# A change to a kernel

A Trainium2 kernel in raw Bass. Each change is traced through the code before it is run; then its result is given, and at the end why.

## The inputs

From the reference program:

~~~python
D_MODEL = 1024
BATCH = 1
SEQ = 512
DEPTH = 2
CHUNK = 64
LEFT_CHUNKS = 8
BAND_CHUNKS = LEFT_CHUNKS + 1
BAND_LEN = BAND_CHUNKS * CHUNK
HEAD_DIM = 64
MIX_A_WIDTH = D_MODEL // 2
MIX_B_WIDTH = D_MODEL - MIX_A_WIDTH
A_HEADS = MIX_A_WIDTH // HEAD_DIM
MAX_REL = 2 * CHUNK
SSM_GROUP = 16
SSM_GROUPS = MIX_B_WIDTH // SSM_GROUP
SSM_STATE = 64
DT_MIN = 1e-3
DT_MAX = 1e-1
C_WIDTH = D_MODEL
C_HEADS = C_WIDTH // HEAD_DIM
SB_BLOCK = 128
D_FF = -(-8 * D_MODEL // (3 * 256)) * 256
DEEPNORM_ALPHA = (2 * DEPTH) ** 0.25
DEEPNORM_BETA = (8 * DEPTH) ** -0.25
LN_EPS = 1e-5
N_EVEN = (DEPTH + 1) // 2
N_ODD = DEPTH // 2
EVEN_IN = 3 * MIX_A_WIDTH + MIX_B_WIDTH
ODD_IN = 3 * C_WIDTH
kernel_name = "hybrid_chunkattn_s5_stickbreak_deepnorm"
~~~

The reference program's inputs, by name, type and shape:

~~~text
x: float32 [1, 512, 1024]
even_w_in: float32 [1, 1024, 2048]
even_rel_bias: float32 [1, 8, 257]
ssm_lambda_re: float32 [1, 32, 64]
ssm_lambda_im: float32 [1, 32, 64]
ssm_b_re: float32 [1, 32, 64, 16]
ssm_b_im: float32 [1, 32, 64, 16]
ssm_c_re: float32 [1, 32, 16, 64]
ssm_c_im: float32 [1, 32, 16, 64]
ssm_d: float32 [1, 32, 16]
ssm_log_dt: float32 [1, 32]
ssm_glu_w: float32 [1, 512, 512]
ssm_glu_b: float32 [1, 512]
even_w_out: float32 [1, 1024, 1024]
odd_w_in: float32 [1, 1024, 3072]
odd_w_out: float32 [1, 1024, 1024]
ffn_w1: float32 [2, 1024, 2816]
ffn_w3: float32 [2, 1024, 2816]
ffn_w2: float32 [2, 2816, 1024]
ln_mix_g: float32 [2, 1024]
ln_mix_b: float32 [2, 1024]
ln_ffn_g: float32 [2, 1024]
ln_ffn_b: float32 [2, 1024]
~~~

## The kernel

This version passes the check below. Parts that the changes do not touch are left out, as marked.

~~~python
import math
from contextlib import ExitStack
import numpy as np
import concourse.bass as bass
from concourse import mybir
P = 128
D = 1024
S = 512
KT = D // P
NT = S // P
DFF = 2816
FT = DFF // P
WA = 512
AT = WA // P
HD = 64
A_HEADS = WA // HD
C_HEADS = D // HD
CHUNK = 64
MAX_REL = 2 * CHUNK
NREL = 2 * MAX_REL + 1
G, GI, PS = 32, 16, 64
PAIRS = G // 2
GQ = G // AT
PQ = PAIRS // AT
L = P // GI
NC = S // L
ALPHA = 4.0 ** 0.25
EPS = 1e-5
QSCALE = HD ** -0.5
MASKED = 1e30
WB = 1024
RAW = 3
WS = 5
TAIL = 4
LAST_TAIL = 5
PLAIN = 2
# ... lines 37 to 50 stand in the diff
F32R = mybir.dt.float32r
AX = mybir.AxisListType
TWO_PI_1 = 6.28125
TWO_PI_2 = math.floor((2 * math.pi - TWO_PI_1) * 2 ** 20) / 2 ** 20
TWO_PI_3 = float(np.float32(2 * math.pi - TWO_PI_1 - TWO_PI_2))
ROUNDER = 1.5 * 2.0 ** 23
PI_BELOW = 3.1415925
HEAD_PAIRS = C_HEADS // 2
PIECE = (((3, 0),), ((2, 0), (0, 384)), ((1, 0),))
PIECE_W = (512, 512, 256)
PIECES = 3 * HEAD_PAIRS
def build(nc, x, even_w_in, rel, lam_re, lam_im, b_re, b_im, c_re, c_im, d_skip, log_dt, glu_w, glu_b,
          even_w_out, odd_w_in, odd_w_out, w1, w3, w2, ln_mix_g, ln_mix_b, ln_ffn_g, ln_ffn_b, out):
    loads, load_of, users = [], [], []
    def block_of(src):
        users.append([len(load_of)])
        load_of.append(len(loads))
        loads.append(src)
    def feature_tile(w, c0):
        block_of(w[:, c0:c0 + P].rearrange("(k p) n -> p k n", p=P))
    def tiles_of(w, r0, c0, cols, n):
        return w[r0:r0 + n * P, c0:c0 + cols].rearrange("(k p) n -> p k n", p=P)
    def row_tiles(w, r0, c0, cols):
        block_of(tiles_of(w, r0, c0, cols, WB // cols))
    ewi, ewo = even_w_in[0], even_w_out[0]
    owi, owo = odd_w_in[0], odd_w_out[0]
    for m in range(AT):
        feature_tile(ewi, 3 * WA + m * P)
    for b in range(4):
        row_tiles(ewi, b * 2 * P, 2 * WA, WA)
    for m in range(AT):
        feature_tile(ewi, m * P)
        feature_tile(ewi, WA + m * P)
    GLU = len(load_of)
    for b in range(2):
        block_of(glu_w[0][:, b * 256:(b + 1) * 256].rearrange("(k p) n -> p k n", p=P))
# ... lines 87 to 95 left out
    P1, P4, P2, P5, P6, P7, P3 = range(7)
    HALF0, HALF1, FULL = "half 0", "half 1", "full"
    BATCHES = JOINED // 2
    G_ORDER = [16, 17] + list(range(2 * JOINED, FREE_TILES)) + list(range(18, FT))
    G_PLAIN = len(G_ORDER)
    TAILS = (TAIL, LAST_TAIL)
    def unit_of(name):
# ... lines 103 to 107 left out
        return (P1, P2, P3, P4, P5, P6, P7)[int(name[0]) - 1], int(name[2:])
# ... lines 109 to 111 left out
    GS = 7 * BATCHES
    SUMS = ("3t", "1t", "2t", "4t"), ("1s", "3s", "N", "L")
    def ffn_blocks(layer):
# ... lines 115 to 123 left out
        for kind, part in UNITS[layer]:
# ... lines 125 to 130 left out
            elif kind == P1:
                row_tiles(w2[layer], 2 * part * P, 0, S)
            elif kind == P3:
                row_tiles(w2[layer], (JOINED + 2 * part) * P, S, S)
            elif kind in (P2, P4):
                if part not in lower_left:
                    lower_left[part] = len(loads)
                    loads.append(tiles_of(w2[layer], (JOINED + 2 * part) * P, 0, S, 2))
# ... lines 139 to 166 left out
    def landed(b):
        return w_landed[load_of[b] % RAW], 16 * (load_of[b] // RAW + 1)
# ... lines 169 to 172 left out
    def out_block(layer, kind, b):
        return out_first(layer) + UNITS[layer].index((kind, b))
# ... lines 175 to 181 left out
    def t_sum_upto(layer, name):
        return 4 * BATCHES * layer + sums_listed(layer, SUMS[0]).index(name) + 1
    def g_sum_upto(layer, name):
        return 4 * BATCHES * layer + sums_listed(layer, SUMS[1]).index(name) + 1
    def read_at(layer, p):
        return UNITS[layer].index((p, BATCHES - 1)) + READ_BEHIND[p]
    def read_before(layer, u):
        return [p for p in READS if read_at(layer, p) == u]
    def read_upto(layer, p):
        in_order = sorted(READS, key=lambda other: read_at(layer, other))
        return 2 * (len(READS) * layer + in_order.index(p) + 1)
    def half_slot(layer, s):
        return (2 * slot(FFN[layer] + PLAIN_BLOCKS) + s) % HALVES
    READS = (P1, P5, P6, P7)
    READ_BEHIND = {P1: 3, P5: WS, P6: WS, P7: WS}
    def turn_of(i, p):
        if p == P4:
            return 7 * (i + 1) - (i == SEVENS - 1)
        return 0 if (i, p) == (0, P1) else 7 * i + p - 1
    def products_upto(layer, i, p):
        return layer * PRODUCTS + turn_of(i, p) + 1
    SUM_ORDER = (P5, P7, P6, P3)
    SUM_BANK = {P5: 6, P6: 7}
    LOWER_ORDER = (P5, P6)
    PLAIN_ORDER = sorted(((i, p) for i in range(SEVENS) for p in (P1, P2, P4, P7, P3)), key=lambda ip: turn_of(*ip))
    ROUND_ORDER = sorted(((i, p) for i in range(SEVENS) for p in range(7)), key=lambda ip: turn_of(*ip))
    def sums_upto(layer, i, p):
        return 4 * (layer * SEVENS + i) + SUM_ORDER.index(p) + 1
    def sum_lowers_upto(layer, i, p):
        return 2 * (layer * SEVENS + i) + LOWER_ORDER.index(p) + 1
    def plain_lowers_upto(layer, i, p):
        return 5 * layer * SEVENS + PLAIN_ORDER.index((i, p)) + 1
    def pair_block(layer, i, row):
        return FFN[layer] + PLAIN_BLOCKS + 2 * i + row
    def tile_of(i, row):
        return PLAIN + (i + 1) // 2 * 2 + row
    ctx = ExitStack()
    with ctx:
        base = 16512
        fence = ctx.enter_context(nc.sbuf_tensor("fence", [P, (229344 - base) // 4], F32))
        at = [base]
        def put(name, shape, dt=F32, off=None):
            o = at[0] if off is None else off
            t = nc.alloc_sbuf_tensor_at(name, shape, dt, offset=o)
            size = (4 * int(np.prod(shape[1:])) + 31) // 32 * 32
            if off is None:
                at[0] += size
            return t, o + size
        def fixed(name, shape, dt=F32):
            return put(name, shape, dt)[0]
        raw = fixed("raw", [P, RAW, WB])
        whi = fixed("whi", [P, WS, WB], F32R)
        wlo = fixed("wlo", [P, WS, WB], F32R)
        x_region = at[0]
# ... lines 236 to 244 stand in the diff
        glo = fixed("glo", [P, FT, S], F32R)
        lnp = fixed("lnp", [P, 2, D])
        g_full, _ = put("g_full", [P, FT, S], F32, g_region + 4 * FT * S)
        gsh, o = put("gsh", [P, 2 * JOINED, 2 * P], F32R, g_region)
        gsl, o = put("gsl", [P, 2 * JOINED, 2 * P], F32R, o)
        assert o <= g_region + 4 * S * FREE_TILES
        thi, o = put("thi", [P, 4, KT // 2, 2 * P], F32R, g_region)
        t_full, _ = put("t_full", [P, 4, KT // 2, 2 * P], F32, o)
        tlo, o = put("tlo", [P, 4, KT // 2, 2 * P], F32R, o)
        assert o <= g_region + 4 * S * FREE_TILES
        kept_sums, o = put("kept_sums", [P, 2, 4, 2 * P], F32, g_region + 4 * S * (FT - 4))
        assert o <= g_region + 4 * S * FT
        whi_half, wlo_half = (w[:].rearrange("p s (h n) -> p (s h) n", h=2) for w in (whi, wlo))
        raw_half = raw[:].rearrange("p s (h n) -> p s h n", h=2)
        arena_end = at[0]
        ident = fixed("ident", [P, P])
        sg = fixed("sg", [P, 2, S])
        gt = fixed("gt", [P, 2, S])
        stats = fixed("stats", [P, NT, 2, 6])
        mv = fixed("mv", [P, NT, 2])
        lns = fixed("lns", [P, NT, 4])
        glub = fixed("glub", [P, AT])
        sm = fixed("sm", [P, 2, 4, 4])
        dd = fixed("dd", [P, AT, GI])
        same = fixed("same", [P, PS])
        m8 = fixed("m8", [P, PAIRS])
        half_pi = fixed("half_pi", [P, 1])
        newest = gt[:, 0, :]
        assert at[0] <= 229344
        e = [arena]
        def even(name, shape, dt=F32):
            t, e[0] = put(name, shape, dt, e[0])
            assert e[0] <= arena_end, (name, e[0] - arena_end)
            return t
        pt = even("pt", [P, 2, NT, S])
# ... lines 280 to 313 left out
        y8, _ = put("y8", [P, L, GQ // 2 * GI], F32, e[0])
        uP = even("uP", [P, L, NC])
        kept, _ = put("kept", [P, S], F32, e[0])
        bnr = even("bnr", [P, PAIRS, GI])
        bni = even("bni", [P, PAIRS, GI])
        t4 = [sg[:, i // 2, (i % 2) * 256:(i % 2 + 1) * 256] for i in range(4)]
        pl, o = put("pl", [PAIRS, 24, P], F32, g_region)
        reltab, o = put("reltab", [A_HEADS, NREL], F32, o)
        relext, o = put("relext", [A_HEADS, 5 * P], F32, o)
        dt2, o = put("dt2", [PAIRS, 2], F32, o)
        assert o <= g_region + 2 * 4 * AT * S
        cdr, o = put("cdr", [P, AT, 2, PS], F32, g_region + 2 * 4 * AT * S)
        cdi, o = put("cdi", [P, AT, 2, PS], F32, o)
        ramp, o = put("ramp", [PAIRS, PAIRS * NC], F32R, o)
        turn_hi, o = put("turn_hi", [PAIRS, 2, P], F32R, o)
        turn_lo, o = put("turn_lo", [PAIRS, 2, P], F32R, o)
        steps, o = put("steps", [PAIRS, PAIRS * NC], F32, o)
        whole, o = put("whole", [P, PAIRS * NC], F32, o)
        count_up, o = put("count_up", [PAIRS, NC], F32, o)
        assert o <= g_region + 4 * (4 * AT * S + 2 * S + 2 * S)
        yhi, o = put("yhi", [P, AT, S], F32R, y_split)
        ylo, o = put("ylo", [P, AT, S], F32R, win_at)
        assert o <= win_at + 4 * 4 * PQ * P
        ohi, o = put("ohi", [P, KT // 2, S], F32R, g_region)
        olo, o = put("olo", [P, KT // 2, S], F32R, o)
        oqk_hi, o = put("oqk_hi", [P, 2, 2, S], F32R, o)
        oqk_lo, o = put("oqk_lo", [P, 2, 2, S], F32R, o)
        ov, o = put("ov", [P, NT, D], F32, o)
        keep, o = put("keep", [P, 2, 2 * S], F32, o)
        wq, o = put("wq", [P, 2, 2 * S], F32, o)
        wT, o = put("wT", [P, 2, NT, S], F32, o)
        assert o <= g_region + 2 * 4 * FT * S, o - g_region
        ps = ctx.enter_context(nc.psum_tensor("ps", [P, 8, S], F32))
# ... lines 347 to 353 left out
        w_hi, w_lo, w_used = sem("w_hi"), sem("w_lo"), sem("w_used")
# ... lines 355 to 387 left out
        joint_hi, joint_lo, g_sum, t_sum, part_read = (
            sem(n) for n in ("joint_hi", "joint_lo", "g_sum", "t_sum", "part_read"))
        t_landed = [sem(f"t_landed{b}") for b in range(BATCHES)]
# ... lines 391 to 430 left out
        def run_ends(runs):
            return [m for m, _, end in runs if end == KT]
# ... lines 433 to 446 left out
        def oqk_ends(n):
            return [m for m, _, end in oqk_runs(n) if end == KT]
        MAG_, AR_, AI_, F_, E_, _, TH8_, TURN8_ = range(8)
# ... lines 450 to 452 left out
        def turned_at(n, t):
            return 0 if n == 0 and t == 3 else 2 * t * S
        def piece_cols(t, w):
            return t[:, 0:2 * w].rearrange("p (h x) -> p h x", h=2)
        def z_of(n):
            return ps[:, 2 * (n % 2):2 * (n % 2) + 2, 0:PIECE_W[n % 3]]
        def segments_upto(n):
            return sum(2 * len(PIECE[i % 3]) for i in range(n))
        def turned_out_by(n):
            return (wt_act, n // 3 + 1) if n % 3 == 1 else (wt_dve, n // 3 * 2 + (1 if n % 3 == 0 else 2))
        def qk_bank(n):
            return 7 - n % 2
        def raw_of(b):
            if b < AT:
                return raw[:, raw_slot(b), :].rearrange("p (k g i) -> p k i g", k=KT, i=GI)
            return raw[:, raw_slot(b), :]
        def by_channel(w):
            return w.rearrange("p (k i g) -> p k i g", k=KT, i=GI)
        def p2p3(i):
            return ps[:, 2 * (i % 2), :]
        def p5p7(i):
            return ps[:, 2 * (i % 2) + 1, :]
        def p1p6(i):
            return ps[:, 4 + i % 2, :]
        def rows_of(i, row):
            if row == 0:
                return p2p3(i)
            return p5p7(i).rearrange("p (h n) -> p h n", h=2)[:, ::-1]
        def gates_of(row):
            return sg[:, row, :] if row == 0 else sg[:, row, :].rearrange("p (h n) -> p h n", h=2)
        def kept_of(i, part, parts=1):
            return kept_sums[:, i % 2, part:part + parts, :].rearrange("p h n -> p (h n)")
        def own_sum(p):
            return gt[:, p == P3, :]
        def raw_part(b, part):
# ... lines 488 to 494 stand in the diff
            if kind in (P5, P6, P7, P4):
                return pair_sum(kind, b).rearrange("p k n -> p (k n)")
            return raw_of(out_first(layer) + u)
        def g_part(kind, b):
            if kind == P5:
                return gt[:, b % 2, :].rearrange("p (k n) -> p k n", k=2)
            k0 = 2 * b + (JOINED if kind in (P2, P4) else 0)
            return g_full[:, k0:k0 + 2, 2 * P * (kind in (P7, P4)):2 * P * (kind in (P7, P4)) + 2 * P]
        def joint_part(t, layer, kind, b):
            e = 2 * JOINT[layer].index((kind, b)) % (2 * JOINED)
            return t[:, e:e + 2, :]
        def out_banks(kind):
            return {P1: (5, 7), P6: (5, 7), P7: (5, 7), P5: (1, 3), P3: (1, 3), P4: (4, 6), P2: (0, 2)}[kind]
        block = ctx.enter_context(nc.Block())
        @block.sync
        def _(sp_):
            eng = nc.sync
            issued = [0]
            def weights_upto(n):
                while issued[0] < len(loads) and users[issued[0]][0] < n:
                    r = issued[0]
                    b = users[r][0]
                    last = users[r - RAW][-1] if r >= RAW else -1
                    if last >= 0 and not paired(last):
                        sp_.wait_ge(w_lo, ordinary(last + 1))
                        for layer in range(2):
                            if out_first(layer) <= last < out_end(layer):
                                kind, part = UNITS[layer][last - out_first(layer)]
                                if kind == P1:
                                    sp_.wait_ge(t_sum, t_sum_upto(layer, f"2t{part}"))
                                if kind in (P2, P4):
                                    sp_.wait_ge(t_sum, t_sum_upto(layer, f"4t{part}"))
                    if last >= 0 and paired(last):
                        layer = passed(last)
                        i, row = divmod(last - FFN[layer] - PLAIN_BLOCKS, 2)
                        sp_.wait_ge(w_sum, sums_upto(layer, i, SUM_ORDER[-1]))
                        sp_.wait_ge(plain_lo, plain_lowers_upto(layer, i, P4 if row else P2))
                    src = loads[r]
                    dst = raw[:, r % RAW, :].rearrange("p (k n) -> p k n", k=src.shape[1])
                    eng.dma_start(dst, src).then_inc(w_landed[r % RAW], 16)
                    issued[0] += 1
                    for layer in range(2):
                        if out_first(layer) <= b < out_end(layer):
                            kind, part = UNITS[layer][b - out_first(layer)]
                            if kind == P1:
                                load_right(layer, part)
            def load_right(layer, b):
                sp_.wait_ge(half_used, products_upto(layer, SEVENS - 1, P1 if b < 2 else P3))
                for k0, store in ((JOINED + 2 * b, t3), (2 * b, t1)):
                    eng.dma_start(store[:, 2 * b:2 * b + 2, :], tiles_of(w2[layer], k0 * P, S, S, 2)).then_inc(t_landed[b], 16)
            xt = x[0].rearrange("(t p) d -> t p d", p=P)
            eng.dma_start(pl[:, 7, :], lam_re[0].rearrange("(a b) p -> a (b p)", b=2)).then_inc(lam_landed, 16)
            eng.dma_start(pl[:, 8, :], lam_im[0].rearrange("(a b) p -> a (b p)", b=2)).then_inc(lam_landed, 16)
            eng.dma_start(dt2[:], log_dt[0].rearrange("(a b) -> a b", b=2)).then_inc(lam_landed, 16)
            eng.dma_start(h[:, 0, :], xt[0]).then_inc(x_landed[0], 16)
            eng.dma_start(h[:, 1, :], xt[1]).then_inc(x_landed[1], 16)
            weights_upto(1)
            for t in range(2, NT):
                eng.dma_start(h[:, t, :], xt[t]).then_inc(x_landed[t], 16)
            weights_upto(3)
            weights_upto(4)
            eng.dma_start(bnr[:], b_re[0].rearrange("(a b) p i -> (b p) a i", b=2)).then_inc(b_landed, 16)
            eng.dma_start(bni[:], b_im[0].rearrange("(a b) p i -> (b p) a i", b=2)).then_inc(b_landed, 16)
            for dst, src in ((cdr, c_re), (cdi, c_im)):
                for dup in range(2):
                    eng.dma_start(dst[:, :, dup, :], src[0].rearrange("(t g) j p -> (g j) t p", g=GQ)).then_inc(
                        c_landed, 16)
            weights_upto(5)
            eng.dma_start(reltab[:], rel[0]).then_inc(rel_landed, 16)
# ... lines 564 to 570 left out
            def store_u(q):
                sp_.wait_ge(proj_out, q + 1)
                eng.dma_start(turned_rows(u_dram, q), uP[:]).then_inc(u_stored, 16)
            def load_u(q):
                sp_.wait_ge(u_stored, 16 * (q + 1))
                if q >= 2:
                    sp_.wait_ge(*ssm_made(q - 2, 7))
                eng.dma_start(u8[:, q % 2].rearrange("p g c -> p (g c)"), u_dram[q]).then_inc(u_landed[q], 16)
            def load_bias(p):
                if p >= 2:
                    sp_.wait_ge(s_biased, segments_upto(3 * (p - 1)))
# ... lines 582 to 584 left out
            def store_kernels(q):
                sp_.wait_ge(gk_ready, q + 1)
                eng.dma_start(gk_dram[q], gk[:].rearrange("p t j -> p (t j)")).then_inc(gk_stored, 16)
            def load_toep(q):
                sp_.wait_ge(gk_stored, 16 * (q + 1))
                if q:
                    sp_.wait_ge(*ssm_made(q - 1, 7))
                else:
                    sp_.wait_ge(const_ready, 4)
# ... lines 594 to 605 left out
            sp_.wait_ge(relext_ready, 2)
            eng.dma_start(rel_dram, relext[:]).then_inc(rel_stored, 16)
            weights_upto(10)
            sp_.wait_ge(rel_stored, 16)
# ... lines 610 to 634 left out
            sp_.wait_ge(pv_done, A_PAIRS)
            sp_.wait_ge(ssm_done, STEPS * AT)
            sp_.wait_ge(cx_ready, 4 * AT)
            sp_.wait_ge(xs_ready, 2 * AT)
            sp_.wait_ge(ao_out, 1)
# ... lines 640 to 643 left out
            for n, upto in ((1, OV + WS), (2, FFN[1] + WS), (3, NBLK)):
                sp_.wait_ge(h_ready, (NT - 1) * n)
                sp_.wait_ge(h_last, n)
# ... lines 647 to 649 left out
            for t in range(NT - 1):
                sp_.wait_ge(h_ready, 3 * (NT - 1) + t + 1)
                eng.dma_start(ot[t], h[:, t, :]).then_inc(out_stored, 16)
            for c in range(2):
                sp_.wait_ge(h_last, 4 + c)
                cols = slice(c * S, (c + 1) * S)
                eng.dma_start(ot[NT - 1][:, cols], h[:, NT - 1, cols]).then_inc(out_stored, 16)
            sp_.wait_ge(out_stored, 16 * (NT + 1))
        @block.gpsimd
        def _(pool):
# ... lines 660 to 698 left out
            def sum_of_products(o_, a, b, c, d, op, signal, value):
                n = int(np.prod(o_.shape[1:]))
                t0, t1 = (gt[:, k, 0:n].rearrange("p (a b c) -> p a b c", b=o_.shape[2], c=GI) for k in range(2))
                eng.tensor_tensor(t0, a, b, ALU.mult).then_inc(pool_self, 1)
                own[0] += 1
                link(eng.tensor_tensor(t1, c, d, ALU.mult))
                eng.tensor_tensor(o_, t0, t1, op).then_inc(signal, 1)
# ... lines 706 to 731 left out
            split[0] = 1
            lower_upto(6)
            pool.wait_ge(tables_ready, 1)
            build_out(0, 0)
            lower_upto(7)
            build_out(0, 1)
            lower_upto(10)
            build_in(1)
            lower_upto(11)
            build_out(1, 0)
            lower_upto(12)
            build_out(1, 1)
            build_in(2)
            lower_upto(13)
            build_out(2, 0)
            lower_upto(14)
            build_out(2, 1)
            build_in(3)
            lower_upto(15)
            build_out(3, 0)
            lower_upto(16)
            build_out(3, 1)
            def norm(n, f):
                lower_upto(f + 2)
            def plain_lowers(layer):
                lower_upto(FFN[layer] + PLAIN_BLOCKS)
                for i, p in PLAIN_ORDER:
                    pool.wait_ge(half_hi, products_upto(layer, i, p))
                    at_ = half_slot(layer, turn_of(i, p))
                    full = own_sum(p) if p in (P7, P3) else raw_part(pair_block(layer, i, p == P4), p != P1)
                    eng.tensor_tensor(wlo_half[:, at_, :], full, whi_half[:, at_, :].bitcast(F32), ALU.subtract).then_inc(plain_lo, 1)
                split[0] = out_first(layer)
                lower_upto(out_first(layer) + FIRST_UNITS)
                split[0] = out_end(layer)
            norm(0, FFN[0])
            plain_lowers(0)
            pool.wait_ge(g_ready, FT)
            pool.wait_ge(joint_lo, max(joint_upto(0, P5, b) for b in range(BATCHES)))
            eng.memset(newest, 1.0).then_inc(const_zero, 1)
            pool.wait_ge(const_zero, 3)
            eng.affine_select(out=newest, in_=newest, compare_op=ALU.is_equal, fill=0.0, base=S - P - 1,
                              pattern=[[-1, S]], channel_multiplier=1).then_inc(newest_ready, 1)
            pool.wait_ge(w_lo, ordinary(out_end(0)))
            norm(1, OV)
            lower_upto(OQK + LEAD + 4)
            for n in range(PIECES):
                for m in oqk_ends(n):
                    lower_upto(min(OQK + m + WS + 1, OOUT + WS))
            lower_upto(OOUT + WS)
            norm(2, FFN[1])
            plain_lowers(1)
            norm(3, NBLK)
        @block.scalar
        def _(act):
            eng = nc.scalar
            rounded = [0]
            own = [0]
            def slot_free(b):
                if b >= WS and paired(b - WS):
                    layer = passed(b) - 1
                    act.wait_ge(half_used, layer * PRODUCTS + min(
                        PRODUCTS, 2 * (PRODUCT_SLOTS + b - FFN[layer] - 2 * FT + 1) - HALVES))
                elif b >= WS:
                    act.wait_ge(w_used, ordinary(b - WS + 1))
            def upper_upto(n):
                while rounded[0] <= min(n, NBLK - 1):
                    b = rounded[0]
                    act.wait_ge(*landed(b))
                    slot_free(b)
                    hi = whi[:, slot(b), :]
                    eng.copy(by_channel(hi) if b < AT else hi, raw_of(b)).then_inc(w_hi, 1)
                    rounded[0] += 1
            def link(ins):
                own[0] += 1
                ins.then_inc(act_self, 1)
                act.wait_ge(act_self, own[0])
            def first_upper(half):
# ... lines 809 to 973 left out
            def glu_gate(m):
# ... lines 975 to 980 left out
                eng.activation(sg[:, m % 2, :], ps[:, GLU_BANK[m], :], ACT.Sigmoid,
# ... lines 982 to 1010 left out
            def ffn(layer):
# ... lines 1012 to 1016 left out
                def plain_gate(m):
# ... lines 1018 to 1021 left out
                    eng.activation(sg[:, m % 2, :], ps[:, 2 * (m % 2), :], ACT.Silu).then_inc(silu_ready, 1)
                def half_upper(s):
# ... lines 1024 to 1030 left out
                    if p in SUM_ORDER:
                        act.wait_ge(w_sum, sums_upto(layer, i, {P5: P6, P6: P3}.get(p, p)))
                        src = ps[:, SUM_BANK[p], :] if p in SUM_BANK else own_sum(p)
                    else:
                        b_ = pair_block(layer, i, p == P4)
                        act.wait_ge(*landed(b_))
                        src = raw_part(b_, p != P1)
                    eng.copy(whi_half[:, half_slot(layer, s), :], src).then_inc(half_hi, 1)
                def keep_p1(i):
                    g = layer * SEVENS + i
                    act.wait_ge(half_used, products_upto(layer, i, P1))
# ... lines 1042 to 1055 left out
                def joint_upper(kind, b):
                    e = JOINT[layer].index((kind, b))
                    if e < JOINED:
                        act.wait_ge(half_used, (layer + 1) * PRODUCTS)
                    else:
                        act.wait_ge(w_used, ordinary(out_block(layer, *JOINT[layer][e - JOINED]) + 1))
                    if kind in (P5, P6, P7, P3):
                        act.wait_ge(g_sum, g_sum_upto(layer, {P5: "1s", P6: "N", P7: "3s", P3: "L"}[kind] + str(b)))
# ... lines 1064 to 1066 left out
                    if kind == P1:
# ... lines 1068 to 1070 left out
                def out_upper(u):
                    kind, part = UNITS[layer][u]
                    b_ = out_first(layer) + u
                    if kind in (P5, P6, P7, P4):
                        act.wait_ge(t_sum, t_sum_upto(layer, {P5: "1t", P6: "2t", P7: "3t", P4: "4t"}[kind] + str(part)))
                    else:
                        act.wait_ge(*landed(b_))
# ... lines 1078 to 1169 left out
            def pair_out(j):
# ... lines 1171 to 1173 left out
                eng.copy(sg[:, j % 2, :], ps[:, 7, :]).then_inc(o_out, 1)
            def mix_upper(j):
# ... lines 1176 to 1178 left out
                eng.copy((ohi if j < EARLY_K else xhi)[:, j, :], sg[:, j % 2, :]).then_inc(omix_hi, 1)
# ... lines 1180 to 1204 left out
        def _(dve):
# ... lines 1206 to 1342 left out
            def first_in(o_, a, b, c, d, op):
                sh = (P, PQ, L, GI)
                t0, t1 = (t.rearrange("p (a l i) -> p a l i", a=PQ, i=GI) for t in (ps[:, 7, :], sg[:, 0, :]))
                count(tt(t0, a[:, 0:PQ].unsqueeze(2).broadcast_to(sh), b[:, 0:PQ, 0:L].unsqueeze(3).broadcast_to(sh),
                         ALU.mult))
                link(tt(t1, c[:, 0:PQ].unsqueeze(2).broadcast_to(sh), d[:, 0:PQ, 0:L].unsqueeze(3).broadcast_to(sh),
                        ALU.mult))
                tt(o_, t0, t1, op).then_inc(wn_ready, 1)
# ... lines 1351 to 1467 left out
            def gated(m):
# ... lines 1469 to 1471 left out
                tt(gt[:, m % 2, :], yT[:, m].rearrange("p t c -> p (t c)"), sg[:, m % 2, :],
# ... lines 1473 to 1528 left out
            def ffn(layer):
# ... lines 1530 to 1538 left out
                def x_sums():
                    half = KT // 2
                    def t_sum(j, a, b, op):
                        return tt(t_of(j), a, b, op)
                    dve.wait_ge(x_ready, NT * (2 * layer + 2))
                    count(t_sum(0, late(0), early(xhi, 0), ALU.subtract))
                    count(t_sum(2, late(half), later(xhi, 0), ALU.subtract))
                    settle()
                    t_sum(0, t_of(0), early(xlo, 0), ALU.subtract).then_inc(x_sum, 1)
                    t_sum(2, t_of(2), later(xlo, 0), ALU.subtract).then_inc(x_sum, 1)
                    dve.wait_ge(x_sum, 4 * layer + 1)
                    t_sum(1, late(half), t_of(0), ALU.subtract).then_inc(x_sum, 1)
                    dve.wait_ge(x_sum, 4 * layer + 3)
                    link(t_sum(3, early(xhi, half), t_of(1), ALU.subtract))
                    t_sum(3, t_of(3), early(xlo, half), ALU.add).then_inc(x_sum, 1)
# ... lines 1554 to 1556 left out
                def plain_g(m):
                    dve.wait_ge(silu_ready, layer * FT + m + 1)
                    dve.wait_ge(w_used, ordinary(f + 2 * m + 2))
                    tt(g_full[:, m, :], ps[:, 2 * (m % 2) + 1, :], sg[:, m % 2, :], ALU.mult).then_inc(g_ready, 1)
                def row_sum(i, p):
# ... lines 1562 to 1568 left out
                    if p == P5:
                        for b_ in b:
                            dve.wait_ge(*landed(b_))
                        a_, c_, op = raw_part(b[1], 0), raw_part(b[1], 1), ALU.add
                    if p == P7:
                        a_, c_, op = raw_part(b[0], 0), raw_part(b[1], 0), ALU.subtract
                    if p == P6:
                        dve.wait_ge(w_sum, sums_upto(layer, i, P5))
                        a_, c_, op = ps[:, SUM_BANK[P5], :], raw_part(b[0], 0), ALU.subtract
# ... lines 1578 to 1593 left out
                def middle_sum(i):
                    g = layer * SEVENS + i
                    dve.wait_ge(half_used, products_upto(layer, i, P7))
# ... lines 1597 to 1611 left out
                    m = tile_of(i, row)
                    dve.wait_ge(row_full, 2 * (layer * SEVENS + i) + row + 1)
                    dve.wait_ge(silu_ready, layer * FT + m + 1)
                    out_ = g_full[:, m, :] if row == 0 else g_full[:, m, :].rearrange("p (h n) -> p h n", h=2)
                    tt(out_, rows_of(i, row), gates_of(row), ALU.mult).then_inc(g_ready, 1)
                def g_lower(j):
                    m = G_ORDER[j]
                    dve.wait_ge(g_hi, plain_upto(layer, j))
                    tt(glo[:, m, :], g_full[:, m, :], ghi[:, m, :].bitcast(F32), ALU.subtract).then_inc(g_lo, 1)
                def joint_lower(kind, b):
                    dve.wait_ge(joint_hi, joint_upto(layer, kind, b))
                    lo, hi = (joint_part(t, layer, kind, b) for t in (gsl, gsh))
                    if kind == P1:
                        eng.scalar_tensor_tensor(out=lo, in0=g_part(kind, b), scalar=-1.0, in1=hi.bitcast(F32),
                                                 op0=ALU.mult, op1=ALU.subtract).then_inc(joint_lo, 1)
                    else:
                        tt(lo, g_part(kind, b), hi.bitcast(F32), ALU.subtract).then_inc(joint_lo, 1)
                def g_lowers(u):
                    kind, part = UNITS[layer][u]
                    if kind in (HALF0, FULL):
                        for j in part:
                            g_lower(j)
                    elif kind != HALF1:
                        joint_lower(kind, part)
                def out_lower(u):
                    b_ = out_first(layer) + u
                    dve.wait_ge(w_hi, ordinary(b_ + 1))
                    tt(wlo[:, slot(b_), :], out_source(layer, u), whi[:, slot(b_), :].bitcast(F32), ALU.subtract).then_inc(w_lo, 1)
                def left_g(b, half):
                    return g_full[:, 2 * b:2 * b + 2, half * 2 * P:(half + 1) * 2 * P]
                def right_g(b, half):
                    return g_full[:, JOINED + 2 * b:JOINED + 2 * b + 2, half * 2 * P:(half + 1) * 2 * P]
                def g_sums(name, b):
                    s1 = g_part(P5, b)
                    if name == "1s":
                        dve.wait_ge(plain_lo, plain_lowers_upto(layer, SEVENS - 1, P3))
                        if b >= 2:
                            dve.wait_ge(joint_lo, joint_upto(layer, P5, b - 2))
                        dve.wait_ge(g_ready, layer * FT + FREE_TILES)
                        tt(s1, left_g(b, 1), right_g(b, 1), ALU.subtract).then_inc(g_sum, 1)
                    if name == "3s":
                        tt(left_g(b, 1), left_g(b, 1), left_g(b, 0), ALU.subtract).then_inc(g_sum, 1)
                    if name == "N":
                        dve.wait_ge(g_sum, g_sum_upto(layer, f"1s{b}"))
                        tt(left_g(b, 0), left_g(b, 0), s1, ALU.subtract).then_inc(g_sum, 1)
                    if name == "L":
                        dve.wait_ge(g_sum, g_sum_upto(layer, f"N{b}"))
                        tt(left_g(b, 0), right_g(b, 0), left_g(b, 0), ALU.subtract).then_inc(g_sum, 1)
                def t_sums(name, b):
                    upper = raw[:, raw_slot(out_block(layer, P1, b)), :].rearrange("p (k n) -> p k n", k=2)
                    if name == "3t":
                        dve.wait_ge(t_landed[b], 32 * (layer + 1))
                        tt(pair_sum(P7, b), pair_sum(P7, b), pair_sum(P5, b), ALU.add).then_inc(t_sum, 1)
                    if name == "1t":
                        tt(pair_sum(P5, b), pair_sum(P5, b), upper, ALU.add).then_inc(t_sum, 1)
                    if name == "2t":
                        dve.wait_ge(half_used, products_upto(layer, SEVENS - 1, P3))
                        dve.wait_ge(t_sum, t_sum_upto(layer, f"3t{b}"))
                        tt(pair_sum(P6, b), pair_sum(P7, b), upper, ALU.add).then_inc(t_sum, 1)
                    if name == "4t":
                        b_ = out_block(layer, P4, b)
                        dve.wait_ge(*landed(b_))
                        dve.wait_ge(t_sum, t_sum_upto(layer, f"2t{b}"))
                        tt(pair_sum(P4, b), pair_sum(P6, b), raw[:, raw_slot(b_), :].rearrange("p (k n) -> p k n", k=2),
                           ALU.add).then_inc(t_sum, 1)
                def sums(names):
                    for name in names.split():
                        if name[:-1] in SUMS[0]:
                            t_sums(name[:-1], int(name[-1]))
                        else:
                            g_sums(name[:-1], int(name[-1]))
                def read_part(p):
                    dve.wait_ge(w_used, ordinary(out_block(layer, p, BATCHES - 1) + 1))
                    rows, half = {P1: (0, 0), P6: (0, 1), P7: (2, 0), P5: (2, 1)}[p]
                    for i, bank in enumerate(out_banks(p)):
                        into = h[:, rows + i, half * S:(half + 1) * S]
                        eng.scalar_tensor_tensor(out=into, in0=into, scalar=ALPHA, in1=ps[:, bank, :], op0=ALU.mult,
                                                 op1=ALU.subtract if p in (P1, P7) else ALU.add).then_inc(part_read, 1)
                x_sums()
                plain_g(0)
                for p in SUM_ORDER:
                    row_sum(0, p)
                t_lower(0)
                t_lower(1)
                sum_lower(0, P5)
                sum_lower(0, P6)
                t_lower(2)
                t_lower(3)
# ... lines 1700 to 1702 left out
                for i in range(SEVENS):
# ... lines 1704 to 1706 left out
                    sum_lower(i + 1, P5)
# ... lines 1708 to 1712 left out
                    row_sum(i + 2, P5)
                    row_sum(i + 2, P7)
# ... lines 1715 to 1769 left out
            def mix_lower(j):
                dve.wait_ge(omix_hi, j + 1)
                hi, lo = (ohi, olo) if j < EARLY_K else (xhi, xlo)
                tt(lo[:, j, :], sg[:, j % 2, :], hi[:, j, :].bitcast(F32), ALU.subtract).then_inc(omix, 1)
# ... lines 1774 to 1806 left out
        def _(pe):
# ... lines 1808 to 1904 left out
            for _ in range(WARM):
# ... lines 1906 to 2127 left out
            def ffn(layer):
# ... lines 2129 to 2147 left out
                def seventh(i, p):
# ... lines 2149 to 2153 left out
                    t = {P5: 0, P6: 1, P7: 2, P4: 3}.get(p)
# ... lines 2155 to 2157 left out
                    if p == P1 and i < 2:
                        pe.wait_ge(x_sum, 4 * layer + 3)
                    if p == P1 and g >= 2:
                        pe.wait_ge(base_ready, g - 1)
                    if p in (P2, P5):
                        row = p == P5
# ... lines 2164 to 2173 left out
                    half = p in (P6, P7, P3, P4)
                    o_ = (p1p6 if p in (P1, P6) else p2p3 if p in (P2, P3) else p5p7)(i)[:, half * 2 * P:(half + 1) * 2 * P]
                    at_ = half_slot(layer, s)
                    wh, wl = (w[:, at_, :].rearrange("p (k n) -> p k n", n=P) for w in (whi_half, wlo_half))
                    for k in range(KT // 2):
                        if t is not None:
                            x_h, x_l = thi[:, t, k, :], tlo[:, t, k, :]
                        else:
                            k_, cols = (k, slice(0, 2 * P)) if p == P1 else (k + KT // 2, slice(0, 2 * P)) if p == P2 else (
                                k + KT // 2, slice(2 * P, 4 * P))
                            x_h, x_l = xhi[:, k_, cols], xlo[:, k_, cols]
                        mm = three(o_, wh[:, k], wl[:, k], x_h, x_l, k == 0, k == KT // 2 - 1)
                    mm.then_inc(half_used, 1)
                for i in range(SEVENS):
                    seventh(i, P1)
                    if i:
                        seventh(i - 1, P4)
                    for p in (P2, P5, P6, P7, P3):
                        seventh(i, p)
                seventh(SEVENS - 1, P4)
                units, first = UNITS[layer], out_first(layer)
                def ready(u):
                    pe.wait_ge(g_lo, plain_upto(layer, units[u][1][-1]))
                def joint(u):
                    kind, part = units[u]
                    pe.wait_ge(w_lo, ordinary(first + u + 1))
                    pe.wait_ge(joint_lo, joint_upto(layer, kind, part))
                    if kind in (P6, P3, P7):
                        pe.wait_ge(part_read, read_upto(layer, {P6: P1, P3: P5, P7: P6}[kind]))
                    begins = kind in (P1, P5) and part == 0
                    hi, lo = (joint_part(t, layer, kind, part) for t in (gsh, gsl))
                    for k in range(2):
                        w = slice(k * S, (k + 1) * S)
                        for i, bank in enumerate(out_banks(kind)):
                            c = slice(i * P, (i + 1) * P)
                            mm = three_wide(ps[:, bank, :], hi[:, k, c], lo[:, k, c], whi[:, slot(first + u), w],
                                            wlo[:, slot(first + u), w], begins and k == 0,
                                            kind in READS and part == BATCHES - 1 and k == 1)
                    mm.then_inc(w_used, 1)
                def plain_half(u):
                    kind, part = units[u]
                    half = kind == HALF1
                    pe.wait_ge(w_lo, ordinary(first + u + 1))
                    ready(u)
                    if half:
                        pe.wait_ge(part_read, read_upto(layer, P7))
                    for ts in ((2, 3), (0, 1)):
                        if u == 0 and ts == (0, 1):
                            pe.wait_ge(g_ready, (layer + 1) * FT)
                        for r, j in enumerate(part):
                            w = slice(r * S, (r + 1) * S)
                            for t in ts:
                                c = slice(t * P, (t + 1) * P)
                                mm = three_wide(ps[:, 2 * t + half, :], ghi[:, G_ORDER[j], c], glo[:, G_ORDER[j], c],
                                                whi[:, slot(first + u), w], wlo[:, slot(first + u), w],
                                                u == 0 and r == 0, False)
                    mm.then_inc(w_used, 1)
                def plain_full(u):
                    pe.wait_ge(w_lo, ordinary(first + u + 1))
                    ready(u)
                    pe.wait_ge(part_read, read_upto(layer, P7))
                    for t in range(NT):
                        mm = token_rows(first + u, G_ORDER[units[u][1][0]], 0, D, ghi, glo, t, 2 * t, 2, False, False)
                    mm.then_inc(w_used, 1)
                for u in range(len(units) - TAILS[layer]):
                    kind = units[u][0]
                    if kind in (HALF0, HALF1):
                        plain_half(u)
                    elif kind == FULL:
                        plain_full(u)
                    else:
                        joint(u)
                place = {u: G_ORDER[units[u][1][0]] for u in range(len(units) - TAILS[layer], len(units))}
                last_blocks(first, len(units), TAILS[layer], ghi, glo, 2 * layer + 1, ready, place)
            ffn(0)
            def v_part(k):
                def run(half):
                    if half == 0:
                        pe.wait_ge(w_lo, ordinary(OV + k + 1))
                    for t in (2 * half, 2 * half + 1):
                        mm = token_rows(OV + k, k, 0, D, xhi, xlo, t, 2 * t, 2, k == 0, k == KT - 1)
                    if half:
                        mm.then_inc(w_used, 1)
                return run
            overlapped(2, [v_part(k) for k in range(KT // 2)])
            for k in range(KT // 2, KT - 1):
                for half in range(2):
                    v_part(k)(half)
            pe.wait_ge(w_lo, ordinary(OV + KT))
            for i, t in enumerate(OV_ORDER):
                token_rows(OV + KT - 1, KT - 1, 0, D, xhi, xlo, t, 2 * t, 2, False, True).then_inc(
                    w_used if i == NT - 1 else ov_done, 1)
            def oqk(n, k0=0, k1=KT):
                b = OQK + n
                if k0 == 0:
                    if n > 1:
                        pe.wait_ge(qk_out, n - 1)
                        if n % 2 == 0 and n >= 6:
                            pe.wait_ge(o_out, n // 2 - 2)
# ... lines 2273 to 2344 left out
            for n in range(-1, PIECES + 1):
                runs = oqk_runs(n)
                if n == -1:
                    m, _, end = runs.pop(0)
# ... lines 2349 to 2409 left out
~~~

## The check

Each version is built for the chip and then run in the instruction-level simulator with its race detector on. The run must end, and the outputs must be finite and agree with the reference within bounds. A version can fail by a data race, a semaphore race, a deadlock, NaN or inf, wrong values, a read of memory that it has not written, or a refusal by the build. The simulator fills memory that was never written with NaN and refuses most reads of bytes that still belong to an earlier tile. The race detector takes semaphore waits and drains, with what follows from them, as order. Queue order serves between TensorE's matmuls and transposes, except in the row-tile case below; on another engine it does not order a compute instruction's write after an earlier compute instruction's read, whatever the distance. It also counts as data races, when nothing orders them, two engines on one PSUM bank and 32-partition quadrant, reads included; two matmuls from different row tiles of one tiling mode into one bank and quadrant; and two Pool instructions in which different Q7 cores both read or both write the same 16 partitions, the cores being counted from each operand's start partition. A wait on an engine's compute instruction covers its earlier compute instructions. Most reads of SBUF or PSUM bytes last written under another tensor's name are refused, padding included.

## Change 1, to the kernel above

~~~diff
--- before.py
+++ after.py
@@ -37,14 +37,16 @@
 HALVES = 2 * WS
 FIRST_UNITS = 3
 WARM = 8
-JOINED = 4
+JOINED = 6
 OUT_ORDER = (
-    "A0 A1 1b0 1b1 5b0 A2 5b1 6b0 6b1 A3 4b0 2b0 A4 7b0 7b1 4b1 2b1 B0 3b0 B1 3b1 B2 B3 B4",
-    "A0 A1 1b0 1b1 5b0 A2 5b1 6b0 6b1 A3 4b0 2b0 7b0 7b1 4b1 2b1 B0 3b0 B1 3b1 B2 B3 F8")
+    "A0 A1 1b0 A2 5b0 1b1 1b2 2b0 6b0 2b1 6b1 6b2 2b2 5b1 4b0 7b0 7b1 7b2 5b2 4b1 4b2 B0 B2 B1 3b0 3b1 3b2",
+    "A0 A1 1b0 5b0 1b1 1b2 2b0 2b1 6b0 6b1 6b2 2b2 5b1 4b0 7b0 5b2 7b1 7b2 4b1 4b2 3b0 B0 F4 B1 3b1 3b2")
 EARLY_SUMS, FIRST_SUMS = "1s0 1s1", "3t0 1t0 2t0"
 SUMS_BEHIND = (
-    {5: "3t1 1t1 2t1 3s0 N0 3s1 N1", 7: "4t0 L0", 8: "L1", 12: "4t1"},
-    {5: "3t1 1t1 2t1 3s0 N0 3s1 N1", 7: "4t0 L0", 8: "L1", 12: "4t1"})
+    {3: "3s0 N0 3t1", 4: "3s1 1s2 3t2", 7: "2t1", 8: "3s2 N2 1t2", 9: "N1 2t2", 11: "1t1", 12: "4t0", 16: "4t1",
+     18: "4t2", 19: "L0 L2", 23: "L1"},
+    {2: "3s0 3t1", 4: "3s1 2t1", 5: "N1", 6: "N0 1s2 3s2 3t2 2t2", 8: "N2", 9: "1t1", 11: "4t0", 14: "1t2", 15: "4t1",
+     17: "L0 4t2", 22: "L1", 23: "L2"})
 ALU = mybir.AluOpType
 ACT = mybir.ActivationFunctionType
 F32 = mybir.dt.float32
@@ -236,9 +238,10 @@
         xhi = fixed("xhi", [P, KT, S], F32R)
         xlo = fixed("xlo", [P, KT, S], F32R)
         arena = at[0]
-        t1, _ = put("t1", [P, JOINED, S], F32, x_region)
-        t3, _ = put("t3", [P, JOINED, S], F32, x_region + 4 * S * KT)
-        t2, _ = put("t2", [P, JOINED, S], F32, x_region + 4 * S * JOINED)
+        t1, o = put("t1", [P, JOINED, S], F32, x_region)
+        t2a, _ = put("t2a", [P, 2, S], F32, o)
+        t3, o = put("t3", [P, JOINED, S], F32, x_region + 4 * S * KT)
+        t2b, _ = put("t2b", [P, 2, S], F32, o)
         h = fixed("h", [P, NT, D])
         g_region = at[0]
         ghi = fixed("ghi", [P, FT, S], F32R)
@@ -488,7 +491,7 @@
             return raw_half[:, raw_slot(b), part, :]
         def pair_sum(kind, b):
             if kind in (P6, P4):
-                return t2[:, 2 * b:2 * b + 2, :]
+                return (t2a, t2b, sg)[b][:]
             return (t1 if kind == P5 else t3)[:, 2 * b:2 * b + 2, :]
         def out_source(layer, u):
             kind, b = UNITS[layer][u]
~~~

### Trace

1. Hunks, without judgement.
 - `JOINED` goes from 4 to 6, so `BATCHES = JOINED // 2` goes from 2 to 3. This alters `G_ORDER`, the sizes of `gsh`/`gsl`, the list `t_landed` and the counts in `t_sum_upto` and `g_sum_upto`.
 - `OUT_ORDER` gets new unit orders for both layers, which move loads, raw slots and weight slots.
 - `SUMS_BEHIND` places the t and g sums at new steps.
 - `t1`, `t3` get six tiles each in the `xhi` and `xlo` bytes; `t2` becomes `t2a` (end of `xhi`) and `t2b` (end of `xlo`).
 - `pair_sum` for P6 and P4 takes `t2a`, `t2b` or `sg` by batch.

2. Do the lists cover everything?
 Layer 0 has 21 joint units (7 kinds, 3 batches) and A0, A1, A2, B0, B1, B2, which is 27. `FREE_TILES` is not printed; with 16, `G_ORDER` is [16, 17], 12 to 15, 18 to 21: ten tiles, six in the halves and four in `TAIL`.
 Layer 1 has 21 units, A0, A1, B0, B1 and F4: five tiles, plus `LAST_TAIL` 5, again ten.
 With "1s0 1s1" and "3t0 1t0 2t0" added, each layer names 12 t sums and 12 g sums once each. The lists are complete.

3. Space.
 `xhi` is 8 tiles of 512 floats. `t1` takes tiles 0 to 5 and `t2a` tiles 6 and 7; `t3` and `t2b` fill `xlo` likewise. `sg` is [P, 2, S], the shape of a pair sum.
 `gsh` and `gsl` take 2 × 12 × 256 × 4 = 24576 bytes, 12 tiles of `ghi`, while `thi` plus `tlo` already need 16 tiles under the same limit. All of it fits.

4. Are the new tile positions written while x is still being read?
 `load_right` waits `P1 if b < 2 else P3`. Batches 0 and 1 write tiles 0 to 3, which P1 reads as `k`. Batch 2 writes tiles 4 and 5, read as `k + KT // 2` by P2 and P3, and waits for the last P3 at turn 131, behind P2 at 127. P4 at 132 takes its operand from `thi`.
 `t2a` and `t2b` are tiles 6 and 7, and "2t" has `dve.wait_ge(half_used, products_upto(layer, SEVENS - 1, P3))`. These four buffers are in order.

5. `sg` as the third P6 buffer: can 2t2 overwrite a gate that is still to be read?
 The last gates come before the output units on VectorE. In layer 0, 2t2 stands at step 9. Unit 5's upper copy waits for `w_used` of unit 0, and unit 0's second half waits `g_ready, (layer + 1) * FT`. A lower product of unit 5 or later, which waits `w_hi`, thus carries that order to VectorE. The loop that calls these helpers is left out, so its exact interleaving is not shown. No fault appears here.

6. `gt` for P5 uses `b % 2`, so batch 2 shares with batch 0. 1s2 has `dve.wait_ge(joint_lo, joint_upto(layer, P5, b - 2))`. In layer 0, 5b0 is unit 4 and 1s2 is at 4; in layer 1 they are 3 and 6. Pool's write to `newest` waits for the maximum over all P5 batches. That reuse is guarded.

7. Now the raw slots, with the new order of sums. Layer 0 units:
 0 A0, 1 A1, 2 1b0, 3 A2, 4 5b0, 5 1b1, 6 1b2, 7 2b0, 8 6b0, 9 2b1, 10 6b1, 11 6b2, 12 2b2, 13 5b1, 14 4b0.
 P1 makes a load through `row_tiles`. P2 and P4 share one, made at the first of the two. P5, P6, P7 take `pair_sum` in `out_source`, so no load is needed for them; the lines after that branch are left out.
 From 1b1 onward the loads are 1b1 (r), 1b2 (r+1), 2b0 (r+2), 2b1 (r+3). `RAW = 3`, so 2b1 lands in the slot of 1b1.

8. Who still reads 1b1's raw slot? Both "1t" and "2t" take `upper = raw[:, raw_slot(out_block(layer, P1, b)), :]...`.
 Before loading 2b1, SP waits `w_lo` for 1b1 and, since `kind == P1`, only `sp_.wait_ge(t_sum, t_sum_upto(layer, f"2t{part}"))`.
 That is sufficient if 1t1 precedes 2t1. The old table had "3t1 1t1 2t1", so the count for 2t1 included 1t1.

9. The new layer 0 order of t sums is 3t0, 1t0, 2t0, 3t1, 3t2, 2t1 (step 7), 1t2, 2t2, 1t1 (step 11), 4t0 and so on. `t_sum_upto(0, "2t1")` is 6, while 1t1 is the ninth. SP may load 2b1 once six sums are done.

10. Could 1t1 still get in before the load? Unit 9 is 2b1. ScalarE's upper copy waits `landed` for that load, and VectorE's `out_lower(9)` waits `w_hi` for it. Step 11 comes after unit 9, with the old table showing that a sum at step 5 (1t1) must precede unit 6 (5b1), so sums and lowers go nearly level.
 Thus 1t1 reads the slot after 2b1's bytes have landed. The read is ordered by `w_hi`, so it is a stale-operand fault rather than an unordered one.

11. What follows: `tt(pair_sum(P5, b), pair_sum(P5, b), upper, ALU.add)` adds lower-left rows of `w2` where upper-left rows are meant. The bytes are finite and written under the name `raw`. Unit 5b1 multiplies by this operand, so four tile rows of the joint product are wrong.

12. Layer 1 has the same. 2t1 is at 4 and 1t1 at 9, with 2b1 at unit 7 in between. 2t2 is at 6 and 1t2 at 14, with 2b2 at unit 11, whose load is three behind 1b2. In layer 0, 1t2 (8) precedes 2t2 (9), so that one is right.

13. Does a hang come first? SP's waits rise in order: 2b1 needs 2t1 (step 7) before unit 9, 2b2 needs 2t2 (9) before unit 12, and the next slot needs 4t0 (12). 4t0 needs the load of 2b0, already landed. 1t2 at 14 for 5b2 at 15 in layer 1 has the old gap of one. No cycle is seen. 4t overwrites of P6 buffers (12, 16, 18) lie at least four steps behind 6b0, 6b1 and 6b2, a wider distance than the old 4t0 at 7 with 6b0 at 7.

14. Weighing: the certain fault is 1t1 reading 1b1's raw slot after 2b1 has replaced it. The SP wait names only 2t, and 1t now comes after it. A reported race is possible if the omitted loop leaves the read unordered with the load, but the `w_hi` chain of unit 9 speaks for order. The forecast is finite wrong values.

Verdict before the run: it gives wrong values (chance of passing: 6 in 100).

### Result

The version failed with a data race.

~~~text
PsumBankConflict: PSUM bank conflict (core 0): PE WRITE(ps) and the earlier DVE READ(ps) both use PSUM bank 1, partitions 0-31, and nothing orders them: the earlier instruction is DVE instruction #629 and engine PE is only synchronized with DVE instructions through #627.
Prior Instruction I-4875 : DVE TensorScalarPtr wait:S[w_used]>=51 out=[dt.float32@h_58_set+2560:[[4096, 128], [1, 512]]] in=[dt.float32@h_58_set+2560:[[4096, 128], [1, 512]], 1.4142135623730951, dt.float32@ps_set+512:[[4096, 128], [1, 512]]] op0=AluOpType.mult reverse0=False op1=AluOpType.add reverse1=False apply_transpose=False is_tensor_scalar_addr=False is_scalar_tensor_tensor=True is_tensor_tensor_scan=False negate_second_output=False  update:S[part_read]++1
Current Instruction I-10051 :  PE Matmult out=[dt.float32@ps_set+512:[[4096, 128], [1, 512]]] in=[dt.float32r@whi_50_set:[[5120, 128], [1, 512]], dt.float32r@ghi_59_set+8192:[[11264, 128], [1, 128]]] start_tensor_calc=False stop_tensor_calc=False tile_size=(128, 128) tile_position=(0, 0) 
~~~

## Trying a fix

The earlier DVE instruction #629 reads PSUM bank 1 into `h` at 2560, row 2, second half: `read_part(P5)`. The PE write uses `ghi` at 8192, tile 16, so it is layer 0's B0 at t=0. B0 waits only `read_upto(layer, P7)`. The new order puts 7b2 at 17 and 5b2 at 18, so `read_at` gives P7 22 and P5 23. P7's count is 6, P5's 8; #627 is likely P7's last read. Formerly P5 was read first. B units write banks 1, 3, 5 and 7, so they need all four reads, whichever kind is last; `plain_full` has the same slip. Waiting there keeps the new unit order. Steps 7 to 12 also hold: 1t1 in both layers and layer 1's 1t2 must precede their 2t.

~~~diff
--- before.py
+++ after.py
@@ -44,7 +44,7 @@
 EARLY_SUMS, FIRST_SUMS = "1s0 1s1", "3t0 1t0 2t0"
 SUMS_BEHIND = (
-    {3: "3s0 N0 3t1", 4: "3s1 1s2 3t2", 7: "2t1", 8: "3s2 N2 1t2", 9: "N1 2t2", 11: "1t1", 12: "4t0", 16: "4t1",
+    {3: "3s0 N0 3t1", 4: "3s1 1s2 3t2", 7: "1t1 2t1", 8: "3s2 N2 1t2", 9: "N1 2t2", 12: "4t0", 16: "4t1",
      18: "4t2", 19: "L0 L2", 23: "L1"},
-    {2: "3s0 3t1", 4: "3s1 2t1", 5: "N1", 6: "N0 1s2 3s2 3t2 2t2", 8: "N2", 9: "1t1", 11: "4t0", 14: "1t2", 15: "4t1",
+    {2: "3s0 3t1", 4: "3s1 1t1 2t1", 5: "N1", 6: "N0 1s2 3s2 3t2 1t2 2t2", 8: "N2", 11: "4t0", 15: "4t1",
      17: "L0 4t2", 22: "L1", 23: "L2"})
 ALU = mybir.AluOpType
@@ -2220,5 +2220,5 @@
                     ready(u)
                     if half:
-                        pe.wait_ge(part_read, read_upto(layer, P7))
+                        pe.wait_ge(part_read, 2 * len(READS) * (layer + 1))
                     for ts in ((2, 3), (0, 1)):
                         if u == 0 and ts == (0, 1):
@@ -2235,5 +2235,5 @@
                     pe.wait_ge(w_lo, ordinary(first + u + 1))
                     ready(u)
-                    pe.wait_ge(part_read, read_upto(layer, P7))
+                    pe.wait_ge(part_read, 2 * len(READS) * (layer + 1))
                     for t in range(NT):
                         mm = token_rows(first + u, G_ORDER[units[u][1][0]], 0, D, ghi, glo, t, 2 * t, 2, False, False)
~~~

B0 now waits for all eight reads of layer 0. The P5 reads need `w_used` of unit 18, and the lowers of units 21 and 22 need slots of 16 and 17, so no cycle shows. In layer 1 the count is P7's as before. SP's wait for 2t now covers 1t, so the raw slots keep 1b1 and 1b2 long enough. Each list still has 12 t sums. The left-out step loop and reuse of `gt` and `sg` may hide another race. Chance of passing: 70 in 100.

The patched version failed with a data race.

~~~text
RaceCondition: Single-core race (core 0)
WRITE(gt_71) without proper synchronization with prior op READ(gt_71) which is DVE instruction #1106, but this WRITE is only synchronized with DVE instructions through #1094.
Prior Instruction I-6035 : DVE TensorTensor wait:S[g_sum]>=13 out=[dt.float32@g_full_62_set:[[11264, 128], [512, 2], [1, 256]]] in=[dt.float32@g_full_62_set:[[11264, 128], [512, 2], [1, 256]], dt.float32@gt_71_set:[[1024, 128], [1, 512]]] op=AluOpType.subtract  update:S[g_sum]++1
Current Instruction I-6039 : DVE TensorTensor wait:S[g_ready]>=38 out=[dt.float32@gt_71_set:[[1024, 128], [1, 512]]] in=[dt.float32@g_full_62_set+2304:[[11264, 128], [512, 2], [1, 256]], dt.float32@g_full_62_set+5376:[[11264, 128], [512, 2], [1, 256]]] op=AluOpType.subtract  update:S[g_sum]++1
Prior Instruction Traceback:
  File 
~~~

### A second try, on top of the first

The run gets past the bank 1 conflict, and another race that it hid now shows; the first patch did not bring it in. The prior read waits `g_sum` >= 13, which is 12 sums of layer 0 plus 1s0, and subtracts `gt` in place from `left_g(0, 0)`: it is layer 1's N0, DVE #1106. The write with `g_ready` >= 38 is 1s2, next in the entry at 6. `gt[:, b % 2]` gives batches 0 and 2 one buffer, and `joint_lo` covers only the operand part of 5b0, at unit 3, before N0. In layer 0, N0 at 3 likely precedes 5b0's lower at unit 4, so that wait covers it. 1s alone overwrites a shared buffer without reading it, so the repair belongs there: wait for N of batch b - 2.

~~~diff
--- before.py
+++ after.py
@@ -1651,4 +1651,5 @@
                         if b >= 2:
                             dve.wait_ge(joint_lo, joint_upto(layer, P5, b - 2))
+                            dve.wait_ge(g_sum, g_sum_upto(layer, f"N{b - 2}"))
                         dve.wait_ge(g_ready, layer * FT + FREE_TILES)
                         tt(s1, left_g(b, 1), right_g(b, 1), ALU.subtract).then_inc(g_sum, 1)
~~~

In layer 1 the order is 1s0, 1s1, 3s0, 3s1, N1, N0, 1s2, so the added wait is for 12 + 6 = 18, which N0 itself completes. In layer 0 N0 also precedes 1s2, so neither wait can hang. Every g sum is a VectorE instruction and raises `g_sum` once. The remaining risk is a later hazard in layer 1: `sg` under 2t2, or the slots around F4 and the tail. Chance of passing: 77 in 100.

The patched version passed the check.

The version passes the check in the simulator; nothing was run on a chip. The patch cures both races; moving 1t1 and 1t2 ahead, which gives up their late places, was not tested alone. "Formerly P5 was read first" holds only against P6 and P7: P1 was read first of all, at 6, and P5 followed at 11. "1s alone overwrites" is false: `tt(pair_sum(P6, b), pair_sum(P7, b), upper, ALU.add)` does too, into `sg` for batch 2. Layer 0's cover and #627 were guesses, since the step loop is left out. SP's wait would have to cover 1t as well if 1t were to stay behind 2t.

## Why change 1 failed

A matmul into a PSUM bank must be ordered after every read of what the bank held in the 32-partition quadrants that the matmul writes. `part_read` is one counter over reads sorted by `read_at`, so a wait for one kind covers only that kind and the kinds sorted before it; the old order put P5 at 11 and P7 at 19.

The second rule, as the check applies it: VectorE's queue does not order a write after an earlier read. With two batches, 1s did not reuse a slot of `gt` within a layer; with three it does.

A chip could be harmed by the first, depending on timing. By the Trainium skill's page "PSUM — Partial Sum Buffer", an overlapping access raises `PSUM_COLLISION` and corrupts the read, and an earlier B0 write adds its product to the sum P5 still has to deliver.

The trace in hindsight. No step visited `pe.wait_ge(part_read, read_upto(layer, P7))`. Step 13 looked for hangs and passed over the PSUM reads, and step 7 stopped its list at unit 14, before 7b2 and 5b2. The wait silently assumes that P7's read comes last; continuing the list to unit 21 would have shown that it no longer does. Step 14 therefore forecast finite wrong values, where the check stopped on a race over PSUM.

Step 6, "That reuse is guarded", is false for layer 1, as the second run showed. It compared 1s2 with the unit 5b0 and not with N0, the other reader of `gt` slot 0.

The raw-slot fault of steps 8 to 12 follows from the printed waits, though how far 1t1 runs behind the load rests on the left-out step loop, and no run reported it: the first stopped on the PSUM race, and from the first try on 1t1 and 1t2 stood before their 2t. The patched version keeps SP's wait on 2t alone, so it rests on that order in the table.

To carry over. When a change reorders work whose counted reads are sorted by position, recompute each wait that names one read as a stand-in for several, and check that it is still the last of those sharing the banks written next. When it adds a batch to buffers used in turn, list every reader of the reused buffer, not only the one that the wait names.
